# A change to a kernel

A Trainium2 kernel in raw Bass. Each change is traced through the code before it is run; then its result is given, and at the end why.

## The inputs

From the reference program:

~~~python
D_MODEL = 1024
BATCH = 1
SEQ = 1024
DEPTH = 1
DEC_BATCH = 8
DEC_SEQ = 8
PAST_LEN = 8192
PAGE_SIZE = 128
D_MIX = D_MODEL
GLA_WIDTH = D_MIX // 2
RG_WIDTH = D_MIX - GLA_WIDTH
N_GLA_HEADS = 4
GLA_DV = GLA_WIDTH // N_GLA_HEADS
GLA_DK = GLA_DV // 2
GLA_QK = N_GLA_HEADS * GLA_DK
GATE_RANK = 16
GATE_TAU = 16.0
GLA_CHUNK = 64
RG_BLOCKS = 8
RG_BLOCK_W = RG_WIDTH // RG_BLOCKS
RG_C = 8.0
CONV_W = 4
D_FF = -(-8 * D_MODEL // (3 * 256)) * 256
DN_ALPHA = (2.0 * DEPTH) ** 0.25
DN_BETA = (8.0 * DEPTH) ** -0.25
LN_EPS = 1e-5
RMS_EPS = 1e-6
IN_SIZES = (GLA_QK, GLA_QK, GLA_WIDTH, GLA_WIDTH, GATE_RANK, RG_WIDTH, RG_WIDTH)
D_IN = sum(IN_SIZES)
IN_SPLITS = tuple(int(s) for s in np.cumsum(IN_SIZES)[:-1])
kernel_name = "hymba_gla_rglru_deepnorm_step"
~~~

The reference program's inputs, by name, type and shape:

~~~text
x_prompt: float32 [1, 1024, 1024]
x_sample: float32 [8, 8, 1024]
state_gla: float32 [1, 8, 4, 64, 128]
state_rglru: float32 [1, 8, 512]
state_conv: float32 [1, 8, 3, 512]
w_in: float32 [1, 1024, 2576]
gla_w_gate: float32 [1, 16, 256]
gla_b_gate: float32 [1, 256]
gla_norm_g: float32 [1, 128]
rg_conv_w: float32 [1, 4, 512]
rg_conv_b: float32 [1, 512]
rg_w_a: float32 [1, 8, 64, 64]
rg_b_a: float32 [1, 512]
rg_w_x: float32 [1, 8, 64, 64]
rg_b_x: float32 [1, 512]
rg_lambda: float32 [1, 512]
w_out: float32 [1, 1024, 1024]
ln1_g: float32 [1, 1024]
ln1_b: float32 [1, 1024]
ffn_w_gate: float32 [1, 1024, 2816]
ffn_w_up: float32 [1, 1024, 2816]
ffn_w_down: float32 [1, 2816, 1024]
ln2_g: float32 [1, 1024]
ln2_b: float32 [1, 1024]
~~~

## The kernel

This version passes the check below. Parts that the changes do not touch are left out, as marked.

~~~python
from contextlib import ExitStack
import concourse.bass as bass
from concourse import mybir
F32 = mybir.dt.float32
F32R = mybir.dt.float32r
ACT = mybir.ActivationFunctionType
ALU = mybir.AluOpType
P = 128
D = 1024
KC = D // P
TP = 1024
NB, LS = 8, 8
TS = NB * LS
T = TP + TS
NT = -(-T // P)
CH = [(0, 3 * P), (3 * P, 3 * P), (6 * P, T - 6 * P)]
CW = CH[0][1]
F = 2816
NF = F // P
NG = NF // 2
DK, DV, CHUNK = 64, 128, 64
STEPS = TP // P
RANK = 16
ZP = 32 + RANK
COL_Q, COL_G, COL_Z, COL_XR, COL_GR = 0, 1024, 1536, 1552, 2064
ALPHA = 2.0 ** 0.25
LN_EPS, RMS_EPS = 1e-5, 1e-6
N_XR, N_QKV, N_GR, N_G, N_WO, N_FFN = 1, 5, 13, 17, 21, 29
def tokens(i):
    return i * P, min(P, T - i * P)
def chunk_of(i):
    return i // 3
def out_bank(n):
    return n % 8 if n < NT else (7, 0, 1, 2)[(n - NT) % 4]
def units(last):
    return [(j, k) for k in range(3) for j in range(2)] if last else [(j, k) for j in range(2) for k in range(3)]
def turns_after(i):
    return range(2 * i - 2, 2 * i) if 0 < i < NT - 2 else range(2 * NT - 6, 2 * NT - 2) if i == NT - 1 else ()
DOWN = (0, 1, 2, 3, 4, 5, 8, 6, 7)
LN2 = (0, 1, 2, 3, 4, 5, 6, 8, 7)
LAST_DOWN = {2: (0, 1, 2), 4: (3, 4, 5), 5: (8, 6, 7)}
LAST_ROWS = {2: [(do, i) for i in (0, 1, 2) for do in ("take", "norm")],
             4: [("take", 3), ("norm", 3), ("take", 4), ("norm", 4), ("take", 5)],
             5: [("norm", 5), ("take", 8), ("take", 6), ("norm", 6), ("norm", 8), ("take", 7), ("norm", 7)]}
LAST_NORM = {2: (0, 1, 2), 4: (3, 4), 5: (5, 6, 8, 7)}
WO_EARLY = 4
Z_AFTER = (3, 6, NT - 1)
class Steps:
    def __init__(self, eng, sem):
        self.eng, self.sem, self.base, self.k = eng, sem, 0, 0
    def __call__(self, ins):
        ins.then_inc(self.sem, 1)
        self.k += 1
        self.eng.wait_ge(self.sem, self.base + self.k)
    def enter(self, i, per):
        self.saved, self.per = self.base + self.k, per
        self.base, self.k = i * per + self.saved, 0
    def leave(self, n):
        assert self.k == self.per, (self.k, self.per)
        self.base, self.k = self.saved + n * self.per, 0
def build(nc, x_prompt, x_sample, state_gla, state_rglru, state_conv, w_in, gla_w_gate, gla_b_gate,
# ... lines 62 to 65 left out
    with ctx:
        def at(name, shape, offset, dt=F32):
            return nc.alloc_sbuf_tensor_at(name, shape, dt, offset=BASE + offset)
        def sem(name):
            return ctx.enter_context(nc.semaphore(name))
        BASE = 16512
        TB = T * 4
        R_HIGH, R_LOW = 0, 8 * TB
        R_OHS = 16 * TB
        R_X = R_OHS + NT * 4096
        R_G = R_X + 32768
        R_RING = R_G + 45056
        R_RAW = R_RING + 4 * TB
        R_CONST = R_RAW + 8192
# ... lines 80 to 83 left out
        rows = at("rows", [P, NT, D], R_OHS)
# ... lines 85 to 90 left out
        x_in = at("x_in", [P, NT, D], R_G)
# ... lines 92 to 94 left out
        def gla(name, shape, bufs=1):
            size = 4
            for s in shape[1:]:
                size *= s
            out = []
            for b in range(bufs):
                out.append(at(f"{name}{b}", shape, g_at[0]))
                g_at[0] += -(-size // 32) * 32
            return out
# ... lines 104 to 107 left out
        vt = gla("vt", [P, 4 * DV], 2)
# ... lines 109 to 140 left out
        def const(name, shape):
            size = 4
            for s in shape[1:]:
                size *= s
            out = at(name, shape, c_at[0])
            c_at[0] += -(-size // 32) * 32
            return out
# ... lines 148 to 162 left out
        res = const("res", [P, NG])
        dec = [const(f"dec{b}", [P, 2, NB]) for b in range(2)]
        dec2 = const("dec2", [P, 2])
        stats = [const(f"stats{b}", [P, 2, 6]) for b in range(2)]
        mv = [const(f"mv{b}", [P, 4]) for b in range(2)]
        wgate = at("wgate", [ZP, 2, P], R_X + 7 * TB + 1024)
        assert c_at[0] <= 229344 - BASE, c_at[0] - (229344 - BASE)
        st_in = at("st_in", [P, 4, 32], R_OHS + 8 * TB)
        st_out = at("st_out", [P, 4, 36], R_OHS + 8 * TB + 512)
        st_rows = at("st_rows", [36, 512], R_X)
        par_rows = at("par_rows", [35, P], R_X + 2048)
        ps = [ctx.enter_context(nc.psum_tensor(f"ps{b}", [P, 512], F32)) for b in range(8)]
        x_loaded = [sem(f"x_loaded{i}") for i in range(NT)]
        raw_loaded = [sem("raw_loaded0"), sem("raw_loaded1")]
        params_loaded, gw_loaded, state_loaded = sem("params_loaded"), sem("gw_loaded"), sem("state_loaded")
        gla_state_loaded, ln1_loaded, ln2_loaded = sem("gla_state_loaded"), sem("ln1_loaded"), sem("ln2_loaded")
        out_stored, states_stored = sem("out_stored"), sem("states_stored")
        ident_made, consts_made, gw_zeroed = sem("ident_made"), sem("consts_made"), sem("gw_zeroed")
        turned, turned_high, turned_low = sem("turned"), sem("turned_high"), sem("turned_low")
        w_high, w_low = sem("w_high"), sem("w_low")
        in_done, in_read = sem("in_done"), sem("in_read")
        zg_done, zg_read, soft_ready, cum_ready = sem("zg_done"), sem("zg_read"), sem("soft_ready"), sem("cum_ready")
        states_turned, states_read = sem("states_turned"), sem("states_read")
        states_back, states_rows = sem("states_back"), sem("states_rows")
        dve_step, act_step, pool_step = sem("dve_step"), sem("act_step"), sem("pool_step")
        lam_abs, lam_ready = sem("lam_abs"), sem("lam_ready")
        conv_ready, gates_done, gates_read = sem("conv_ready"), sem("gates_done"), sem("gates_read")
        decay_ready, room_ready, root_ready, h_ready = sem("decay_ready"), sem("room_ready"), sem("root_ready"), sem("h_ready")
        d_ready, exp_ready, prep_ready = sem("d_ready"), sem("exp_ready"), sem("prep_ready")
        a_done, b_done, tok_ready, sc_ready, o_ready = (sem(n) for n in ("a_done", "b_done", "tok_ready", "sc_ready", "o_ready"))
        vb_ready, kv_done, kv_read = sem("vb_ready"), sem("kv_done"), sem("kv_read")
        gx_ready, poly_ready, tanh_ready, gelu_done = (sem(n) for n in ("gx_ready", "poly_ready", "tanh_ready", "gelu_done"))
        sq_ready, ms_done, rs_ready, o_normed, sg_ready, yg_ready = (
            sem(n) for n in ("sq_ready", "ms_done", "rs_ready", "o_normed", "sg_ready", "yg_ready"))
        y_high, yr_high, y_low, y_low2 = sem("y_high"), sem("yr_high"), sem("y_low"), sem("y_low2")
        op_done, op_read = sem("op_done"), sem("op_read")
        var_ready, std_ready, ln_z, ln_scaled, ln_done = (
            sem(n) for n in ("var_ready", "std_ready", "ln_z", "ln_scaled", "ln_done"))
        ln_done_v, fold_done = sem("ln_done_v"), sem("fold_done")
        gate_done, up_done, silu_ready, hid_ready, hid_high, hid_low = (
            sem(n) for n in ("gate_done", "up_done", "silu_ready", "hid_ready", "hid_high", "hid_low"))
        down_done, down_read = sem("down_done"), sem("down_read")
# ... lines 205 to 212 left out
        def raw3(n, c=KC):
            return raw[n % 2][:, :].rearrange("p (c n) -> p c n", c=c)
        block = ctx.enter_context(nc.Block())
        @block.sync
        def _(sp):
            def x_rows(i):
                return xp_v[i * P:(i + 1) * P, :] if i < NT - 1 else xs_v
            def piece(n, slot, src, dst=None, reused=True):
                if reused:
                    sp.wait_ge(w_low, n - 1)
                sp.dma_start(raw3(slot) if dst is None else dst, src).then_inc(raw_loaded[slot % 2], 16)
            def w_in_tile(col):
                return w_in_v[:, :, bass.ds(col, P)]
            sp.dma_start(x_in[:, 0, :], x_rows(0)).then_inc(x_loaded[0], 16)
            piece(0, 0, w_in_v[:, :, COL_Z:COL_Z + RANK], raw[0][:, 0:KC * RANK].rearrange("p (c n) -> p c n", c=KC),
                  reused=False)
            for i in range(1, 4):
                sp.dma_start(x_in[:, i, :], x_rows(i)).then_inc(x_loaded[i], 16)
            piece(1, 1, w_in_tile(COL_XR), reused=False)
            for i in range(4, NT):
                w = tokens(i)[1]
                sp.dma_start(x_in[0:w, i, :], x_rows(i)).then_inc(x_loaded[i], 16)
            for n in range(2, 5):
                piece(n, n, w_in_tile(COL_XR + (n - 1) * P))
            sp.wait_ge(gw_zeroed, 1)
            for c in range(4):
                for m, w in enumerate((rg_w_a, rg_w_x)):
# ... lines 240 to 250 left out
            for j in range(2):
                piece(N_G + j, N_G + j, w_in_tile(COL_G + j * P))
            sp.wait_ge(states_rows, 1)
            sp.dma_start(conv_p[0, 0], st_rows[0:3, :]).then_inc(states_stored, 16)
            sp.dma_start(conv_s.rearrange("l b w c -> (l b w) c"), st_rows[3:27, :]).then_inc(states_stored, 16)
            sp.dma_start(rg_p[0], st_rows[27:28, :]).then_inc(states_stored, 16)
            sp.dma_start(rg_s[0], st_rows[28:36, :]).then_inc(states_stored, 16)
            for j in range(2, 4):
                piece(N_G + j, N_G + j, w_in_tile(COL_G + j * P))
            sp.wait_ge(kv_read, STEPS + 2)
            sp.dma_start(gla_p[0, 0].rearrange("(p q) d v -> (q d) p v", q=2), s_p[:, :, :]).then_inc(states_stored, 16)
            for p in range(2):
                sp.dma_start(gla_s[0, :, 2 * p:2 * p + 2].rearrange("b q d v -> (q d) b v"),
                             s_s[:, p, :, :]).then_inc(states_stored, 16)
            for m in range(8):
                q = m % 4
                piece(N_WO + m, N_WO + m, w_out_v[:, 2 * q:2 * q + 2, (m // 4) * 512:(m // 4) * 512 + 512],
                      raw3(N_WO + m, 2))
            sp.wait_ge(y_low, NT)
            sp.wait_ge(y_low2, NT)
            for i in range(NT):
                w = tokens(i)[1]
                sp.dma_start(rows[0:w, i, :], x_rows(i)).then_inc(x_loaded[i], 16)
            for j, w in enumerate((ln1_g, ln1_b)):
                sp.dma_start(ln1[:, j, :], w[0:1, :].broadcast_to([P, D])).then_inc(ln1_loaded, 16)
            def ffn_pieces(g):
                for j in range(2):
                    for m in range(2):
                        k = 3 * j + m
                        piece(g * 6 + (N_FFN + k), N_FFN + k, w_gu_v[m][:, :, bass.ds(g * 256 + j * P, P)])
                    k = 3 * j + 2
                    piece(g * 6 + (N_FFN + k), N_FFN + k, w_dn_v[bass.ds(g * 256 + j * P, P), :],
                          raw[(N_FFN + k) % 2][:, :])
            ffn_pieces(0)
            for j, w in enumerate((ln2_g, ln2_b)):
                sp.dma_start(ln2[:, j, :], w[0:1, :].broadcast_to([P, D])).then_inc(ln2_loaded, 16)
            with sp.Fori(1, NG) as g:
                ffn_pieces(g)
            for r, i in enumerate(LN2[:-1]):
                sp.wait_ge(ln_done, NT + r + 1)
                w = tokens(i)[1]
                dst = yp_v[i * P:(i + 1) * P, :] if i < NT - 1 else ys_v
                sp.dma_start(dst, rows[0:w, i, :]).then_inc(out_stored, 16)
            i = LN2[-1]
            for half, done, count in ((0, ln_done, 2 * NT), (1, ln_done_v, 1)):
                cols = slice(half * 512, half * 512 + 512)
                sp.wait_ge(done, count)
                sp.dma_start(yp_v[i * P:(i + 1) * P, cols], rows[:, i, cols]).then_inc(out_stored, 16)
            sp.wait_ge(out_stored, 16 * (NT + 1))
            sp.wait_ge(states_stored, 16 * 7)
        @block.gpsimd
        def _(pool):
# ... lines 303 to 306 left out
            pool.affine_select(out=ident[:, :], in_=ident[:, :], compare_op=ALU.is_equal, fill=0.0, base=0,
                               pattern=[[-1, P]], channel_multiplier=1).then_inc(ident_made, 1)
            def low(n, slot, dst, src):
                pool.wait_ge(w_high, n + 1)
                pool.tensor_tensor(dst[0], src, dst[1].bitcast(F32), ALU.subtract).then_inc(w_low, 1)
            def ring_low(n, slot):
                low(n, slot, (wl[slot % 2][:, :, :], wh[slot % 2][:, :, :]), raw3(slot))
            pool.dma_start(par_rows[0:16, :], rg_conv_w.rearrange("l j (c p) -> (l j c) p", p=P)).then_inc(params_loaded, 16)
            for r, src in ((16, rg_conv_b), (20, rg_b_a), (24, rg_b_x), (28, rg_lambda), (32, gla_b_gate), (34, gla_norm_g)):
                n = src.shape[1] // P
                pool.dma_start(par_rows[r:r + n, :], src.rearrange("l (c p) -> (l c) p", p=P)).then_inc(params_loaded, 16)
            for r in (0, 32):
                pool.dma_start(wgate[r:r + RANK, :, :], gla_w_gate[0].rearrange("r (a n) -> r a n", a=2)
# ... lines 320 to 348 left out
            def gelu_poly(m):
                w = CH[m % 3][1]
                pool.wait_ge(gx_ready, m + 1)
                if m >= 2:
                    pool.wait_ge(gelu_done, m - 1)
                a, b = gx[m % 2][:, 0:w], gt[m % 2][:, 0:w]
                step(pool.tensor_tensor(b, a, a, ALU.mult))
                step(pool.tensor_scalar(b, b, 0.044715, 1.0, ALU.mult, ALU.add))
                pool.tensor_tensor(b, b, a, ALU.mult).then_inc(poly_ready, 1)
# ... lines 358 to 364 left out
            def wo_low(m):
                q, b = m % 4, m // 4
                low(N_WO + m, N_WO + m, (wo_l[b][:, 2 * q:2 * q + 2, :], wo_h[b][:, 2 * q:2 * q + 2, :]),
                    raw3(N_WO + m, 2))
# ... lines 369 to 375 left out
            for m in range(WO_EARLY, 8):
                wo_low(m)
            def affine(r, i, ln, base, cols=slice(0, D)):
                w = tokens(i)[1]
                pool.wait_ge(ln_scaled, base + r + 1)
                pool.tensor_tensor(rows[0:w, i, cols], rows[0:w, i, cols], ln[0:w, 1, cols], ALU.add).then_inc(ln_done, 1)
            def ffn_low(g, k):
                j, m = k // 3, k % 3
                if m < 2:
                    low(g * 6 + (N_FFN + k), N_FFN + k, (gu_l[m][j][:, :, :], gu_h[m][j][:, :, :]), raw3(N_FFN + k))
                else:
                    low(g * 6 + (N_FFN + k), N_FFN + k, (wd_l[j][:, :], wd_h[j][:, :]), raw[(N_FFN + k) % 2][:, :])
# ... lines 388 to 404 left out
        def _(act):
            step = Steps(act, act_step)
            def turn_high(n):
                i, g = n // 2, n % 2
                t0, w = tokens(i % NT)
                act.wait_ge(turned, n + 1)
                act.activation(act_h[:, 4 * g:4 * g + 4, t0:t0 + w],
                               ps[3 + n % 4][:, :].rearrange("p (c t) -> p c t", c=4)[:, :, 0:w],
                               ACT.Copy).then_inc(turned_high, 1)
            def high(n, slot, dst, src, uses):
                act.wait_ge(raw_loaded[slot % 2], uses)
                act.activation(dst, src, ACT.Copy).then_inc(w_high, 1)
            def loads(n, slot):
                return (n - slot % 2) * 8 + 16
            def ring_high(n, slot):
                act.wait_ge(in_done, n * 3 - 3)
                high(n, slot, wh[slot % 2][:, :, :], raw3(slot), loads(n, slot))
            def read(n, k, out):
                act.wait_ge(in_done, n * 3 + (k + 1))
                act.activation(out, ps[k][:, 0:CH[k][1]], ACT.Copy).then_inc(in_read, 1)
            high(0, 0, wh[0][:, :, 0:RANK], raw[0][:, 0:KC * RANK].rearrange("p (c n) -> p c n", c=KC), 16)
            for n in range(2 * NT):
# ... lines 427 to 429 left out
            for k, (c0, cn) in enumerate(CH):
                act.wait_ge(in_done, k + 1)
                act.activation(z[:, c0:c0 + cn], ps[k][0:ZP, 0:cn], ACT.Copy).then_inc(in_read, 1)
            ring_high(2, 2)
            act.wait_ge(states_read, 1)
# ... lines 435 to 443 left out
            act.wait_ge(lam_abs, 1)
            act.activation(e0[:, :], e0[:, :], ACT.Exp, scale=-1.0).then_inc(lam_ready, 1)
            step(act.activation(soft[:, :, :], soft[:, :, :], ACT.Exp, scale=-1.0))
            act.activation(soft[:, :, :], soft[:, :, :], ACT.Ln, bias=1.0).then_inc(soft_ready, 1)
# ... lines 448 to 452 left out
            def rg_tanh(i, k):
                c0, cn = CH[k]
                if k == 0:
                    act.wait_ge(h_ready, i + 1)
                act.wait_ge(gates_done, i * 3 + (k + 1))
                act.activation(t1[:, c0:c0 + cn], ps[3][:, 0:cn], ACT.Tanh, bias=cur[:, 0:1], scale=0.5)
                act.activation(t2[:, c0:c0 + cn], ps[4][:, 0:cn], ACT.Tanh, bias=cur[:, 1:2],
                               scale=0.5).then_inc(gates_read, 1)
            def qkv_body(i, n0, dst):
                ch = i + (n0 - N_QKV) // 2
                n = i * 2 + n0
                def tile(j, k):
                    c0, cn = CH[k]
                    read(n + j, k, dst[:, bass.ds(i * 2 + j, 1), c0:c0 + cn])
# ... lines 467 to 474 left out
                act.activation(t1[:, :], t1[:, :], ACT.Exp, bias=cur[:, 3:4],
                               scale=cur[:, 3:4]).then_inc(decay_ready, 1)
                ring_high(n + 2, n0 + 2)
                tile(1, 0)
                act.wait_ge(room_ready, ch + 1)
                act.activation(tn[:, :], tn[:, :], ACT.Sqrt, scale=-1.0).then_inc(root_ready, 1)
                tile(1, 1)
                tile(1, 2)
# ... lines 483 to 488 left out
            def exps(s):
                w = tokens(s)[1]
                t0 = tokens(s)[0]
                act.wait_ge(d_ready, s + 1)
                act.activation(een[:, :, 0:w], een[:, :, 0:w], ACT.Exp, scale=1 / 16)
                act.activation(enb[:, :, 0:w], cum[:, :, t0:t0 + w], ACT.Exp, scale=-1 / 16)
                act.activation(eb[:, :, 0:w], cum[:, :, t0:t0 + w], ACT.Exp, scale=1 / 16).then_inc(exp_ready, 1)
            def to_tokens(s):
                w = tokens(s)[1]
                act.wait_ge(a_done, s + 1)
                act.activation(k2t[s % 2][0:w, :], ps[4][0:w, 0:2 * P], ACT.Copy)
                act.activation(vt[s % 2][0:w, :], ps[5][0:w, :], ACT.Copy).then_inc(tok_ready, 1)
            def gelu_tanh(m):
                w = CH[m % 3][1]
                act.wait_ge(poly_ready, m + 1)
                act.activation(gt[m % 2][:, 0:w], gt[m % 2][:, 0:w], ACT.Tanh,
                               scale=0.7978845608028654).then_inc(tanh_ready, 1)
            exps(0)
            for m in range(12):
# ... lines 508 to 512 left out
                act.wait_ge(in_done, n * 3 + k + 1)
                act.activation(gx[m % 2][:, 0:CH[k][1]], ps[k][:, 0:CH[k][1]], ACT.Copy).then_inc(gx_ready, 1)
                if k == 2:
                    ring_high(n + 2, n + 2)
# ... lines 517 to 520 left out
                if m == STEPS + 1:
                    act.wait_ge(states_back, 1)
                    act.activation(st_rows[:, :], ps[4][0:36, :], ACT.Copy).then_inc(states_rows, 1)
                if m == STEPS + 2:
                    act.wait_ge(o_ready, STEPS + 1)
                    act.activation(sq[:, :], qk[:, 0, :], ACT.Square).then_inc(sq_ready, 1)
            gelu_tanh(11)
            def wo_high(m):
                q, b = m % 4, m // 4
                n = N_WO + m
                high(n, n, wo_h[b][:, 2 * q:2 * q + 2, :], raw3(n, 2), loads(n, n))
            for h in range(4):
# ... lines 533 to 538 left out
                step(ins)
                act.activation(rs[:, :], rs[:, :], ACT.Exp, scale=-0.5).then_inc(rs_ready, 1)
                if h < 3:
                    act.activation(sq[:, :], qk[:, h + 1, :], ACT.Square).then_inc(sq_ready, 1)
# ... lines 543 to 547 left out
                for k, (c0, cn) in enumerate(CH):
# ... lines 549 to 553 left out
                    if h == 3:
                        new = range(3 * k, 3 * k + 3)
                        for i in new:
                            t0, w = tokens(i)
                            act.activation(act_h[:, 4:8, t0:t0 + w], xr[:, :, t0:t0 + w], ACT.Copy).then_inc(yr_high, 1)
                        act.wait_ge(yg_ready, u + 1)
                        for i in new:
                            t0, w = tokens(i)
                            act.activation(act_h[:, 0:4, t0:t0 + w], qk[:, :, t0:t0 + w], ACT.Copy).then_inc(y_high, 1)
                if h < 2:
                    ring_high(n + 2, n + 2)
            for m in range(WO_EARLY, 8):
                wo_high(m)
            def ln_scale(r, i, base):
                w = tokens(i)[1]
                m = mv[r % 2]
                act.wait_ge(var_ready, base + r + 1)
                act.activation(m[0:w, 1:2], m[0:w, 1:2], ACT.Sqrt).then_inc(std_ready, 1)
                act.wait_ge(std_ready, base + r + 1)
                act.wait_ge(ln_z, base + r + 1)
                for cols in (slice(0, D),) if base + r < 2 * NT - 1 else (slice(0, 512), slice(512, D)):
                    act.activation(rows[0:w, i, cols], rows[0:w, i, cols], ACT.Copy, scale=m[0:w, 1:2]).then_inc(ln_scaled, 1)
            def ffn_high(g, k):
                j, m = k // 3, k % 3
                n = g * 6 + (N_FFN + k)
                if m < 2:
                    high(n, N_FFN + k, gu_h[m][j][:, :, :], raw3(N_FFN + k), loads(n, N_FFN + k))
                else:
                    high(n, N_FFN + k, wd_h[j][:, :], raw[(N_FFN + k) % 2][:, :], loads(n, N_FFN + k))
            act.wait_ge(op_done, NT)
            for i in range(NT):
                if i == NT - 1:
                    act.wait_ge(op_done, 2 * NT)
                    ffn_high(0, 2)
# ... lines 588 to 594 left out
            def silu(g, u, k):
                cn = CH[k][1]
                act.wait_ge(gate_done, g * 6 + (u + 1))
                act.activation(sl[u % 2][:, 0:cn], ps[u % 2][:, 0:cn], ACT.Silu).then_inc(silu_ready, 1)
            def hidden_high(g, u, j, k):
                c0, cn = CH[k]
                act.wait_ge(hid_ready, g * 6 + (u + 1))
                act.activation(hid[j][:, c0:c0 + cn], hf[u % 2][:, 0:cn], ACT.Copy).then_inc(hid_high, 1)
            def ffn(g, first=False, last=False):
                for u, (j, k) in enumerate(units(last)):
                    silu(g, u, k)
# ... lines 606 to 631 left out
        def _(dve):
            step = Steps(dve, dve_step)
            def turn_low(n):
                i, g = n // 2, n % 2
                t0, w = tokens(i % NT)
                dve.wait_ge(turned_high, n + 1)
                dve.tensor_tensor(act_l[:, 4 * g:4 * g + 4, t0:t0 + w],
                                  ps[3 + n % 4][:, :].rearrange("p (c t) -> p c t", c=4)[:, :, 0:w],
                                  act_h[:, 4 * g:4 * g + 4, t0:t0 + w].bitcast(F32),
                                  ALU.subtract).then_inc(turned_low, 1)
# ... lines 642 to 678 left out
            dve.wait_ge(gw_loaded, 16 * 16)
            def sample(tile, a, b):
                return tile.rearrange("p (b t) -> p b t", b=NB)[:, :, a:b]
            def rg_conv(ch, k):
# ... lines 683 to 705 left out
            def rg_decay(ch):
                dve.wait_ge(decay_ready, ch + 1)
                step(dve.scalar_tensor_tensor(out=tn[:, :], in0=t1[:, :], scalar=1.0, in1=tn[:, :],
                                              op0=ALU.add, op1=ALU.mult))
                dve.tensor_scalar(t1[:, :], tn[:, :], -1.0, 1.0, ALU.mult, ALU.add)
                step(dve.scalar_tensor_tensor(out=tn[:, :], in0=tn[:, :], scalar=2.0, in1=tn[:, :],
                                              op0=ALU.subtract, op1=ALU.mult))
                dve.tensor_scalar(tn[:, :], tn[:, :], 0.0, None, ALU.min).then_inc(room_ready, 1)
                step(dve.scalar_tensor_tensor(out=t2[:, :], in0=t2[:, :], scalar=1.0, in1=xc[:, :],
                                              op0=ALU.add, op1=ALU.mult))
            def rg_scan(ch):
                one = bass.ds(ch, 1)
                x_t = xr[:, one, :].rearrange("p o t -> p (o t)")
                dve.tensor_copy(st_out[:, one, 0:3], xr[:, one, TP - 3:TP])
                dve.tensor_copy(st_out[:, one, 3:27].rearrange("p o (b w) -> p (o b) w", w=3), sample(x_t[:, TP:T], LS - 3, LS))
                dve.wait_ge(root_ready, ch + 1)
                step(dve.scalar_tensor_tensor(out=t2[:, :], in0=t2[:, :], scalar=0.5, in1=tn[:, :],
                                              op0=ALU.mult, op1=ALU.mult))
                first_a, first_u = sample(t1[:, TP:T], 0, 1), sample(t2[:, TP:T], 0, 1)
                h0 = st_in[:, one, 24:32].rearrange("p o (b w) -> p (o b) w", w=1)
                tmp = tn[:, 0:NB].rearrange("p (b w) -> p b w", w=1)
                step(dve.tensor_tensor(tmp, first_a, h0, ALU.mult))
                dve.tensor_tensor(first_u, first_u, tmp, ALU.add)
                step(dve.memset(first_a, 0.0))
                step(dve.tensor_tensor_scan(x_t, t1[:, :], t2[:, :], 0.0, ALU.mult, ALU.add))
                dve.tensor_copy(st_out[:, one, 27:28], xr[:, one, TP - 1:TP])
                dve.tensor_copy(st_out[:, one, 28:36].rearrange("p o (b w) -> p (o b) w", w=1),
                                sample(x_t[:, TP:T], LS - 1, LS)).then_inc(h_ready, 1)
            for k in range(3):
                rg_conv(0, k)
# ... lines 736 to 745 left out
            dve.wait_ge(h_ready, 5)
            def spread(s):
                t0, w = tokens(s)
                c = CHUNK if s < STEPS else LS
                b = cum[:, :, t0:t0 + w].rearrange("p a (n c) -> p a n c", c=c)
                dve.tensor_tensor(een[:, :, 0:w].rearrange("p a (n c) -> p a n c", c=c),
                                  b[:, :, :, c - 1:c].broadcast_to([P, 2, w // c, c]), b,
                                  ALU.subtract).then_inc(d_ready, 1)
            def prep(s):
                t0, w = tokens(s)
                b = s % 2
                c = CHUNK if s < STEPS else LS
                if s >= 2:
                    dve.wait_ge(b_done, s - 1)
                dve.wait_ge(exp_ready, s + 1)
                for q in range(2):
                    r = slice(64 * q, 64 * q + 64)
                    dve.scalar_tensor_tensor(out=qe[b][r, :, q, 0:w], in0=qk[r, 0:2, t0:t0 + w], scalar=DK ** -0.5,
                                             in1=eb[r, :, 0:w], op0=ALU.mult, op1=ALU.mult)
                dve.tensor_tensor(ke[b][:, :, 0:w], qk[:, 2:4, t0:t0 + w], enb[:, :, 0:w], ALU.mult)
                dve.tensor_copy(dec[b][:, :, 0:w // c], eb[:, :, c - 1:w:c])
                if s < STEPS:
                    dve.tensor_tensor(ka[b][:, :, :], qk[:, 2:4, t0:t0 + 64], een[:, :, 0:64], ALU.mult)
                    step(dve.tensor_tensor(k2[b][:, :, 64:128], qk[:, 2:4, t0 + 64:t0 + 128], een[:, :, 64:128], ALU.mult))
                    for q in range(2):
                        r = slice(64 * q, 64 * q + 64)
                        dve.tensor_tensor(qi[b][r, :, q, :], qe[b][r, :, q, 64:128],
                                          dec[b][r, :, 0:1].broadcast_to([64, 2, 64]), ALU.mult)
                    dve.tensor_tensor(k2[b][:, :, 0:64], ka[b][:, :, :],
                                      dec[b][:, :, 1:2].broadcast_to([P, 2, 64]), ALU.mult).then_inc(prep_ready, 1)
                else:
                    dve.tensor_tensor(k2[b][:, :, 0:w], qk[:, 2:4, t0:t0 + w], een[:, :, 0:w],
                                      ALU.mult).then_inc(prep_ready, 1)
            def mask(s):
                b = s % 2
                dve.wait_ge(a_done, s + 1)
                if s < STEPS:
                    p3 = ps[3][:, :].rearrange("p (h c) -> p h c", h=4)
                    dve.tensor_tensor(sc[b][0:64, :, :], p3[0:64, :, :],
                                      causal[0:64, :].rearrange("p (o c) -> p o c", o=1).broadcast_to([64, 4, P]), ALU.mult)
                    dve.tensor_tensor(sc[b][64:128, :, 64:128], p3[64:128, :, 64:128],
                                      causal[64:128, 64:128].rearrange("p (o c) -> p o c", o=1).broadcast_to([64, 4, 64]),
                                      ALU.mult).then_inc(sc_ready, 1)
                else:
                    dve.tensor_tensor(sc[b][0:TS, :, 0:TS], ps[3][0:TS, :].rearrange("p (h c) -> p h c", h=4)[:, :, 0:TS],
                                      smask[:, :].rearrange("p (o c) -> p o c", o=1).broadcast_to([TS, 4, TS]),
                                      ALU.mult).then_inc(sc_ready, 1)
            def take(s):
                t0, w = tokens(s)
                b = s % 2
                if s < STEPS:
                    step(dve.tensor_tensor(dec2[:, :], dec[b][:, :, 0], dec[b][:, :, 1], ALU.mult))
                dve.wait_ge(b_done, s + 1)
                dve.tensor_copy(qk[:, :, t0:t0 + w], ps[6][:, :].rearrange("p (h c) -> p h c", h=4)[:, :, 0:w]
                                ).then_inc(o_ready, 1)
                if s < STEPS:
                    for p in range(2):
# ... lines 803 to 805 left out
            def gelu(m):
                c, (c0, cn) = m // 3, CH[m % 3]
                a, b = gx[m % 2][:, 0:cn], gt[m % 2][:, 0:cn]
                dve.wait_ge(tanh_ready, m + 1)
                step(dve.scalar_tensor_tensor(out=b, in0=b, scalar=1.0, in1=a, op0=ALU.add, op1=ALU.mult))
                dve.scalar_tensor_tensor(out=xr[:, c, c0:c0 + cn], in0=b, scalar=0.5, in1=xr[:, c, c0:c0 + cn],
                                         op0=ALU.mult, op1=ALU.mult).then_inc(gelu_done, 1)
            def spread_v(h):
                if h == 0:
                    dve.wait_ge(tok_ready, STEPS + 1)
                elif h >= 2:
                    dve.wait_ge(kv_done, h - 1)
                dve.tensor_tensor(vb[h % 2][0:TS, :, :],
                                  vt[STEPS % 2][0:TS, h * DV:(h + 1) * DV].rearrange("p (o v) -> p o v", o=1).broadcast_to([TS, NB, DV]),
                                  bmask[:, :].rearrange("p (b o) -> p b o", o=1).broadcast_to([TS, NB, DV]),
                                  ALU.mult).then_inc(vb_ready, 1)
            spread(0)
            prep(0)
            def sample_state(p):
                dve.wait_ge(kv_done, 2 * p + 2)
                for e in range(NB):
                    ins = dve.scalar_tensor_tensor(
                        out=s_s[:, p, e, :], in0=s_s[:, p, e, :], scalar=dec[STEPS % 2][:, p, e:e + 1],
                        in1=ps[3 if e < 4 else 7][:, (e % 4) * DV:(e % 4 + 1) * DV], op0=ALU.mult, op1=ALU.add)
                ins.then_inc(kv_read, 1)
            for m in range(12):
                if m >= 2:
                    gelu(m - 2)
                if m + 1 <= STEPS:
                    if m:
                        dve.wait_ge(prep_ready, m + 1)
                    spread(m + 1)
                if m <= STEPS:
                    mask(m)
                if 1 <= m <= STEPS + 1:
                    take(m - 1)
                if m + 1 <= STEPS:
                    prep(m + 1)
# ... lines 844 to 861 left out
                    dve.wait_ge(sg_ready, u + 1)
                    dve.tensor_tensor(qk[:, h, c0:c0 + cn], qk[:, h, c0:c0 + cn], sg[u % 2][:, 0:cn],
                                      ALU.mult).then_inc(yg_ready, 1)
                    if h == 3:
                        for i in range(3 * k, 3 * k + 3):
                            t0, w = tokens(i)
                            dve.wait_ge(y_high, i + 1)
                            dve.tensor_tensor(act_l[:, 0:4, t0:t0 + w], qk[:, :, t0:t0 + w],
                                              act_h[:, 0:4, t0:t0 + w].bitcast(F32), ALU.subtract).then_inc(y_low, 1)
            def out_read(i, half):
                w = tokens(i)[1]
                n = half * NT + i
                dve.wait_ge(x_loaded[i], 32)
                dve.wait_ge(op_done, n + 1)
                r = rows[0:w, i, half * 512:half * 512 + 512]
                ins = dve.scalar_tensor_tensor(out=r, in0=r, scalar=ALPHA, in1=ps[out_bank(n)][0:w, :],
                                               op0=ALU.mult, op1=ALU.add)
                ins.then_inc(op_read, 1)
            def norm(r, i, base, src, ln):
                w = tokens(i)[1]
                if base + r >= 2:
                    dve.wait_ge(ln_scaled, base + r - 1)
                st, m = stats[r % 2], mv[r % 2]
                for half in range(2):
                    ins = dve.bn_stats(st[0:w, half, :], src[half])
                step(ins)
                step(dve.bn_aggr(m[0:w, 0:2], st[0:w, :, :]))
                step(dve.tensor_scalar(m[0:w, 1:2], m[0:w, 1:2], LN_EPS, None, ALU.add))
                dve.reciprocal(m[0:w, 1:2], m[0:w, 1:2]).then_inc(var_ready, 1)
                if base == 0 or i < NT - 1:
                    pieces = [(rows[0:w, i, :], rows[0:w, i, :], ln[0:w, 0, :])]
                else:
                    pieces = [(rows[0:w, i, 512 * q:512 * q + 512], src[q], ln[0:w, 0, 512 * q:512 * q + 512]) for q in range(2)]
                for out, x, g in pieces:
                    ins = dve.scalar_tensor_tensor(out=out, in0=x, scalar=m[0:w, 0:1], in1=g,
                                                   op0=ALU.subtract, op1=ALU.mult)
                ins.then_inc(ln_z, 1)
            def halves(i):
                w = tokens(i)[1]
                return [rows[0:w, i, 512 * q:512 * q + 512] for q in range(2)]
            for i in range(NT):
                out_read(i, 0)
            dve.memset(rows[TS:P, NT - 1, :], 0.0)
            dve.wait_ge(ln1_loaded, 32)
            for i in range(NT):
# ... lines 907 to 909 left out
                for n in turns_after(i):
                    turn_low(2 * NT + n)
            def down_rows(g, i):
                for half in range(2):
                    n = 2 * DOWN.index(i) + half
                    dve.wait_ge(down_done, g * (2 * NT) + (n + 1))
                    r = rows[:, i, half * 512:half * 512 + 512]
                    dve.scalar_tensor_tensor(out=r, in0=r, scalar=res[:, bass.ds(g, 1)], in1=ps[4 + n % 4][:, :],
                                             op0=ALU.mult, op1=ALU.add).then_inc(down_read, 1)
            def last_norm(i):
                dve.wait_ge(down_read, (NG - 1) * (2 * NT) + 2 * DOWN.index(i) + 2)
                if i == NT - 1:
                    dve.wait_ge(fold_done, 1)
                norm(LN2.index(i), i, NT, [ps[q][0:TS, :] for q in range(2)] if i == NT - 1 else halves(i), ln2)
            def ffn(g, first=False, last=False):
                for u, (j, k) in enumerate(units(last)):
# ... lines 926 to 929 left out
                                      ALU.mult).then_inc(hid_ready, 1)
                    dve.wait_ge(hid_high, g * 6 + (u + 1))
                    prompt = min(cn, TP - c0)
                    ins = dve.tensor_tensor(hid[j][:, T + TS + c0:T + TS + c0 + prompt], hf[u % 2][:, 0:prompt],
                                            hid[j][:, c0:c0 + prompt].bitcast(F32), ALU.subtract)
                    if prompt < cn:
                        ins = dve.tensor_tensor(hid[j][:, T:T + TS], hf[u % 2][:, prompt:cn],
                                                hid[j][:, TP:T].bitcast(F32), ALU.subtract)
                    ins.then_inc(hid_low, 1)
                    if first and u == 0:
                        turn_low(4 * NT - 2)
                        turn_low(4 * NT - 1)
                    if last and u in LAST_DOWN:
                        for do, i in LAST_ROWS[u]:
                            down_rows(g, i) if do == "take" else last_norm(i)
                if not last:
                    for i in DOWN:
                        down_rows(g, i)
            ffn(0, first=True)
            with dve.Fori(1, NG - 1) as g:
                ffn(g)
            dve.wait_ge(ln2_loaded, 32)
            ffn(NG - 1, last=True)
            dve.wait_ge(ln_scaled, 2 * NT + 1)
            half = rows[:, LN2[-1], 512:D]
            dve.tensor_tensor(half, half, ln2[:, 1, 512:D], ALU.add).then_inc(ln_done_v, 1)
        @block.tensor
        def _(pe):
            def turn(n, rows_t, w):
                g = n % 2
                if n >= 4:
                    pe.wait_ge(turned_low, n - 3)
                for c in range(4):
                    f = (4 * g + c) * P
                    ins = pe.transpose(ps[3 + n % 4][:, c * P:c * P + w], rows_t[0:w, f:f + P], ident[0:w, 0:w])
                ins.then_inc(turned, 1)
            def split_product(out, terms):
                last = len(terms) - 1
                for c, (sh, sl_, mh, ml) in enumerate(terms):
                    pe.matmul(out, sh, mh, start=(c == 0), stop=False)
                    pe.matmul(out, sh, ml, start=False, stop=False)
                    ins = pe.matmul(out, sl_, mh, start=False, stop=(c == last))
                return ins
            def project(n, slot, k, bank_read, count):
                c0, cn = CH[k]
                if k == 0:
                    pe.wait_ge(w_low, n + 1)
                pe.wait_ge(bank_read, count)
                split_product(ps[k][:, 0:cn],
                              [(wh[slot % 2][:, c, :], wl[slot % 2][:, c, :],
                                act_h[:, c, c0:c0 + cn], act_l[:, c, c0:c0 + cn]) for c in range(KC)]
                              ).then_inc(in_done, 1)
            pe.wait_ge(ident_made, 1)
            for i in range(NT):
                w = tokens(i)[1]
                pe.wait_ge(x_loaded[i], 16)
                for g in range(2):
                    turn(2 * i + g, x_in[:, i, :], w)
                if i in Z_AFTER:
                    k = Z_AFTER.index(i)
                    pe.wait_ge(turned_low, 2 * (3 * k + 3))
                    c0, cn = CH[k]
                    if k == 0:
                        pe.wait_ge(w_low, 1)
                    for c in range(KC):
                        pe.matmul(ps[k][0:ZP, 0:cn], wh[0][:, c, 0:ZP], act_h[:, c, c0:c0 + cn], start=(c == 0), stop=False)
                        ins = pe.matmul(ps[k][0:ZP, 0:cn], wh[0][:, c, 0:ZP], act_l[:, c, c0:c0 + cn],
                                        start=False, stop=(c == KC - 1))
                    ins.then_inc(in_done, 1)
            pe.wait_ge(state_loaded, 32)
# ... lines 1000 to 1019 left out
            def gates(ch, k):
                c0, cn = CH[k]
                pe.wait_ge(conv_ready, ch * 3 + (k + 1))
                if k:
                    pe.wait_ge(gates_read, ch * 3 + k)
                pe.matmul(ps[3][:, 0:cn], gw[:, 0, :], xc[:, c0:c0 + cn], start=True, stop=True)
                pe.matmul(ps[4][:, 0:cn], gw[:, 1, :], xc[:, c0:c0 + cn], start=True, stop=True).then_inc(gates_done, 1)
# ... lines 1027 to 1033 left out
            def scores(s):
                t0, w = tokens(s)
                b = s % 2
                if s:
                    pe.wait_ge(tok_ready, s)
                for h in range(4):
                    pe.transpose(ps[5][0:w, h * DV:(h + 1) * DV], v[:, h, t0:t0 + w], ident[:, :])
                pe.wait_ge(prep_ready, s + 1)
                if s:
                    pe.wait_ge(sc_ready, s)
                p3 = ps[3][:, :].rearrange("p (h c) -> p h c", h=4)
                for p in range(2):
# ... lines 1046 to 1053 left out
                for p in range(2):
                    ins = pe.transpose(ps[4][0:w, p * P:(p + 1) * P], k2[b][:, p, 0:w], ident[:, :])
                ins.then_inc(a_done, 1)
            def attend(s):
                w = tokens(s)[1]
                b = s % 2
                pe.wait_ge(sc_ready, s + 1)
                pe.wait_ge(tok_ready, s + 1)
                if s:
                    pe.wait_ge(o_ready, s)
                    pe.wait_ge(kv_read, s)
                if s == STEPS:
# ... lines 1066 to 1080 left out
                if s < STEPS:
                    for h in range(4):
                        p, q = h // 2, h % 2
                        ins = pe.matmul(ps[7][64 * q:64 * q + 64, p * DV:(p + 1) * DV],
                                        k2t[b][:, h * DK:(h + 1) * DK], vt[b][:, h * DV:(h + 1) * DV],
                                        start=True, stop=True)
                ins.then_inc(b_done, 1)
            def sample_kv(h):
                p, q = h // 2, h % 2
                pe.wait_ge(vb_ready, h + 1)
                if h == 2:
                    pe.wait_ge(kv_read, STEPS + 1)
                for e, bank in enumerate((3, 7)):
                    ins = pe.matmul(ps[bank][64 * q:64 * q + 64, :], k2t[STEPS % 2][0:TS, h * DK:(h + 1) * DK],
                                    vb[h % 2][0:TS, 4 * e:4 * e + 4, :], start=True, stop=True)
                ins.then_inc(kv_done, 1)
# ... lines 1097 to 1113 left out
            def mean_square(h):
                pe.wait_ge(sq_ready, h + 1)
                if h:
                    pe.wait_ge(rs_ready, h)
                for k, (c0, cn) in enumerate(CH):
                    pe.matmul(ps[3 + k][:, 0:cn], ones[:, :], sq[:, c0:c0 + cn], start=True, stop=True
                              ).then_inc(ms_done, 1)
# ... lines 1121 to 1132 left out
            for half in range(2):
                pe.wait_ge(w_low, N_WO + 4 * half + 4)
                for i in range(NT):
# ... lines 1136 to 1144 left out
                    elif n >= NT:
                        pe.wait_ge(op_read, NT if n < NT + 4 else n - 3)
                    split_product(ps[out_bank(n)][0:w, :],
                                  [(act_h[:, c, t0:t0 + w], act_l[:, c, t0:t0 + w], wo_h[half][:, c, :], wo_l[half][:, c, :])
# ... lines 1149 to 1213 left out
_INS = ["x_prompt", "x_sample", "state_gla", "state_rglru", "state_conv", "w_in", "gla_w_gate", "gla_b_gate",
        "gla_norm_g", "rg_conv_w", "rg_conv_b", "rg_w_a", "rg_b_a", "rg_w_x", "rg_b_x", "rg_lambda", "w_out",
        "ln1_g", "ln1_b", "ffn_w_gate", "ffn_w_up", "ffn_w_down", "ln2_g", "ln2_b"]
_OUTS = [(1, 1024, 1024), (8, 8, 1024), (1, 1, 4, 64, 128), (1, 1, 512), (1, 1, 3, 512),
         (1, 8, 4, 64, 128), (1, 8, 512), (1, 8, 3, 512)]
def kernel(**inputs):
# ... lines 1220 to 1224 left out
    for name in _INS:
        a = _np.ascontiguousarray(inputs[name])
        arrays[f"in_{name}"] = a
        args.append(nc.dram_tensor(f"in_{name}", a.shape, mybir.dt.from_np(a.dtype), kind="ExternalInput").ap())
    for i, shape in enumerate(_OUTS):
        args.append(nc.dram_tensor(f"out_{i}", shape, F32, kind="ExternalOutput").ap())
# ... lines 1231 to 1234 left out
~~~

## The check

Each version is built for the chip and then run in the instruction-level simulator with its race detector on. The run must end, and the outputs must be finite and agree with the reference within bounds. A version can fail by a data race, a semaphore race, a deadlock, NaN or inf, wrong values, a read of memory that it has not written, or a refusal by the build. The simulator fills memory that was never written with NaN and refuses most reads of bytes that still belong to an earlier tile.

## Change 1, to the kernel above

~~~diff
--- before.py
+++ after.py
@@ -39,9 +39,6 @@
 DOWN = (0, 1, 2, 3, 4, 5, 8, 6, 7)
 LN2 = (0, 1, 2, 3, 4, 5, 6, 8, 7)
 LAST_DOWN = {2: (0, 1, 2), 4: (3, 4, 5), 5: (8, 6, 7)}
-LAST_ROWS = {2: [(do, i) for i in (0, 1, 2) for do in ("take", "norm")],
-             4: [("take", 3), ("norm", 3), ("take", 4), ("norm", 4), ("take", 5)],
-             5: [("norm", 5), ("take", 8), ("take", 6), ("norm", 6), ("norm", 8), ("take", 7), ("norm", 7)]}
 LAST_NORM = {2: (0, 1, 2), 4: (3, 4), 5: (5, 6, 8, 7)}
 WO_EARLY = 4
 Z_AFTER = (3, 6, NT - 1)
@@ -172,6 +169,7 @@
         st_rows = at("st_rows", [36, 512], R_X)
         par_rows = at("par_rows", [35, P], R_X + 2048)
         ps = [ctx.enter_context(nc.psum_tensor(f"ps{b}", [P, 512], F32)) for b in range(8)]
+        x_half_loaded = sem("x_half_loaded")
         x_loaded = [sem(f"x_loaded{i}") for i in range(NT)]
         raw_loaded = [sem("raw_loaded0"), sem("raw_loaded1")]
         params_loaded, gw_loaded, state_loaded = sem("params_loaded"), sem("gw_loaded"), sem("state_loaded")
@@ -189,7 +187,8 @@
         conv_ready, gates_done, gates_read = sem("conv_ready"), sem("gates_done"), sem("gates_read")
         decay_ready, room_ready, root_ready, h_ready = sem("decay_ready"), sem("room_ready"), sem("root_ready"), sem("h_ready")
         d_ready, exp_ready, prep_ready = sem("d_ready"), sem("exp_ready"), sem("prep_ready")
-        a_done, b_done, tok_ready, sc_ready, o_ready = (sem(n) for n in ("a_done", "b_done", "tok_ready", "sc_ready", "o_ready"))
+        a_done, b_done, tok_ready, sc_ready, o_ready = (
+            sem(n) for n in ("a_done", "b_done", "tok_ready", "sc_ready", "o_ready"))
         vb_ready, kv_done, kv_read = sem("vb_ready"), sem("kv_done"), sem("kv_read")
         gx_ready, poly_ready, tanh_ready, gelu_done = (sem(n) for n in ("gx_ready", "poly_ready", "tanh_ready", "gelu_done"))
         sq_ready, ms_done, rs_ready, o_normed, sg_ready, yg_ready = (
@@ -223,7 +222,8 @@
                 sp.dma_start(raw3(slot) if dst is None else dst, src).then_inc(raw_loaded[slot % 2], 16)
             def w_in_tile(col):
                 return w_in_v[:, :, bass.ds(col, P)]
-            sp.dma_start(x_in[:, 0, :], x_rows(0)).then_inc(x_loaded[0], 16)
+            sp.dma_start(x_in[:, 0, 0:512], x_rows(0)[:, 0:512]).then_inc(x_half_loaded, 16)
+            sp.dma_start(x_in[:, 0, 512:D], x_rows(0)[:, 512:D]).then_inc(x_loaded[0], 16)
             piece(0, 0, w_in_v[:, :, COL_Z:COL_Z + RANK], raw[0][:, 0:KC * RANK].rearrange("p (c n) -> p c n", c=KC),
                   reused=False)
             for i in range(1, 4):
@@ -572,7 +572,8 @@
                 act.wait_ge(std_ready, base + r + 1)
                 act.wait_ge(ln_z, base + r + 1)
                 for cols in (slice(0, D),) if base + r < 2 * NT - 1 else (slice(0, 512), slice(512, D)):
-                    act.activation(rows[0:w, i, cols], rows[0:w, i, cols], ACT.Copy, scale=m[0:w, 1:2]).then_inc(ln_scaled, 1)
+                    act.activation(rows[0:w, i, cols], rows[0:w, i, cols], ACT.Copy,
+                                   scale=m[0:w, 1:2]).then_inc(ln_scaled, 1)
             def ffn_high(g, k):
                 j, m = k // 3, k % 3
                 n = g * 6 + (N_FFN + k)
@@ -717,7 +718,8 @@
                 one = bass.ds(ch, 1)
                 x_t = xr[:, one, :].rearrange("p o t -> p (o t)")
                 dve.tensor_copy(st_out[:, one, 0:3], xr[:, one, TP - 3:TP])
-                dve.tensor_copy(st_out[:, one, 3:27].rearrange("p o (b w) -> p (o b) w", w=3), sample(x_t[:, TP:T], LS - 3, LS))
+                dve.tensor_copy(st_out[:, one, 3:27].rearrange("p o (b w) -> p (o b) w", w=3),
+                                sample(x_t[:, TP:T], LS - 3, LS))
                 dve.wait_ge(root_ready, ch + 1)
                 step(dve.scalar_tensor_tensor(out=t2[:, :], in0=t2[:, :], scalar=0.5, in1=tn[:, :],
                                               op0=ALU.mult, op1=ALU.mult))
@@ -816,11 +818,10 @@
                 elif h >= 2:
                     dve.wait_ge(kv_done, h - 1)
                 dve.tensor_tensor(vb[h % 2][0:TS, :, :],
-                                  vt[STEPS % 2][0:TS, h * DV:(h + 1) * DV].rearrange("p (o v) -> p o v", o=1).broadcast_to([TS, NB, DV]),
+                                  vt[STEPS % 2][0:TS, h * DV:(h + 1) * DV].rearrange("p (o v) -> p o v", o=1)
+                                  .broadcast_to([TS, NB, DV]),
                                   bmask[:, :].rearrange("p (b o) -> p b o", o=1).broadcast_to([TS, NB, DV]),
                                   ALU.mult).then_inc(vb_ready, 1)
-            spread(0)
-            prep(0)
             def sample_state(p):
                 dve.wait_ge(kv_done, 2 * p + 2)
                 for e in range(NB):
@@ -828,6 +829,8 @@
                         out=s_s[:, p, e, :], in0=s_s[:, p, e, :], scalar=dec[STEPS % 2][:, p, e:e + 1],
                         in1=ps[3 if e < 4 else 7][:, (e % 4) * DV:(e % 4 + 1) * DV], op0=ALU.mult, op1=ALU.add)
                 ins.then_inc(kv_read, 1)
+            spread(0)
+            prep(0)
             for m in range(12):
                 if m >= 2:
                     gelu(m - 2)
@@ -891,7 +894,8 @@
                 if base == 0 or i < NT - 1:
                     pieces = [(rows[0:w, i, :], rows[0:w, i, :], ln[0:w, 0, :])]
                 else:
-                    pieces = [(rows[0:w, i, 512 * q:512 * q + 512], src[q], ln[0:w, 0, 512 * q:512 * q + 512]) for q in range(2)]
+                    pieces = [(rows[0:w, i, 512 * q:512 * q + 512], src[q], ln[0:w, 0, 512 * q:512 * q + 512])
+                              for q in range(2)]
                 for out, x, g in pieces:
                     ins = dve.scalar_tensor_tensor(out=out, in0=x, scalar=m[0:w, 0:1], in1=g,
                                                    op0=ALU.subtract, op1=ALU.mult)
@@ -939,9 +943,23 @@
                     if first and u == 0:
                         turn_low(4 * NT - 2)
                         turn_low(4 * NT - 1)
-                    if last and u in LAST_DOWN:
-                        for do, i in LAST_ROWS[u]:
-                            down_rows(g, i) if do == "take" else last_norm(i)
+                    if last and u == 2:
+                        for i in (0, 1, 2):
+                            down_rows(g, i)
+                            last_norm(i)
+                    if last and u == 4:
+                        for i in (3, 4):
+                            down_rows(g, i)
+                            last_norm(i)
+                        down_rows(g, 5)
+                    if last and u == 5:
+                        last_norm(5)
+                        down_rows(g, 8)
+                        down_rows(g, 6)
+                        last_norm(6)
+                        last_norm(8)
+                        down_rows(g, 7)
+                        last_norm(7)
                 if not last:
                     for i in DOWN:
                         down_rows(g, i)
@@ -982,8 +1000,11 @@
             pe.wait_ge(ident_made, 1)
             for i in range(NT):
                 w = tokens(i)[1]
-                pe.wait_ge(x_loaded[i], 16)
                 for g in range(2):
+                    if i == 0 and g == 0:
+                        pe.wait_ge(x_half_loaded, 16)
+                    else:
+                        pe.wait_ge(x_loaded[i], 16)
                     turn(2 * i + g, x_in[:, i, :], w)
                 if i in Z_AFTER:
                     k = Z_AFTER.index(i)
~~~

### Trace

1. The hunks, in the diff's order.
 - Constants: `LAST_ROWS` is deleted. `LAST_DOWN` and `LAST_NORM` stay.
 - Semaphores: `x_half_loaded = sem("x_half_loaded")` is added before the `x_loaded` list.
 - The `a_done ... o_ready` tuple is rewrapped.
 - Sync queue: the one load of `x_in[:, 0, :]` becomes two loads, columns 0:512 on `x_half_loaded` and 512:D on `x_loaded[0]`, each +16.
 - ScalarE `ln_scale`: rewrapped.
 - VectorE `rg_scan`: the copy into `st_out[:, one, 3:27]` is rewrapped.
 - VectorE `spread_v`: `.broadcast_to` goes on a new line. `spread(0)` and `prep(0)` move below `def sample_state`.
 - VectorE `norm`: the `pieces` list is rewrapped.
 - VectorE `ffn`: the loop over `LAST_ROWS[u]` becomes three explicit blocks for u of 2, 4 and 5.
 - TensorE: the wait on `x_loaded[i]` moves inside `for g in range(2)`, and for i = 0, g = 0 it becomes a wait on `x_half_loaded`.

2. Do the two transposes of row tile 0 read only what their waits cover? `turn(n, rows_t, w)` has `g = n % 2` and `f = (4 * g + c) * P`, and reads `rows_t[0:w, f:f + P]`. For n = 0, g = 0: f = 0, 128, 256, 384, so columns 0 to 511. For n = 1, g = 1: f = 512, 640, 768, 896, so columns 512 to 1023. The first DMA writes exactly 0:512 and the second exactly 512:1024, on all 128 partitions, and w = 128. The g = 0 wait needs `x_half_loaded` at 16 and the g = 1 wait needs `x_loaded[0]` at 16. The Trainium skill's DMA page says that only the full 16 means all the data has landed. Each wait asks for that full count on a semaphore carrying one DMA so far. The reads are covered.

3. Could the two loads finish out of order and satisfy the wrong wait? Two DMAs on one queue are not ordered in completion. They increment different semaphores, so an early finish of the second half cannot raise `x_half_loaded`. With one shared semaphore there would be a mixed count; here there is not. TensorE executes in program order, so n = 0 waits on its own half first, whichever lands first.

4. Does `x_loaded[0]` still reach the later threshold? Increments: +16 from the second half, then +16 from `sp.dma_start(rows[0:w, i, :], x_rows(i)).then_inc(x_loaded[i], 16)`, giving 32. `out_read` waits `dve.wait_ge(x_loaded[i], 32)`. For i = 0 the sum is 16 + 16 = 32, as required; had both halves used `x_loaded[0]`, the sum would be 48 and the wait could pass early. For i = 4 and i = 8 nothing changes: 16 then 32. The reload is issued after `sp.wait_ge(y_low, NT)`, long after TensorE's wait for 16, because y_low follows from the projections. The increment to 32 cannot mix with the first wait.

5. Does the first half stay ordered before later reuse of its bytes? `x_in` is at R_G and is reused by the `gla` buffers and others. TensorE's g = 0 transposes come after the `x_half_loaded` wait, and `turned` 1 comes from the last of them. Any later writer ordered behind the transposes of tile 0 is therefore behind both DMAs. That is the same release point as when one DMA filled the tile. The allocation lines behind R_G are partly left out, but neither the offset nor the extent of `x_in` changed.

6. The waits for i from 1 to 8. i = 1: g = 0 waits 16 on `x_loaded[1]`, and g = 1 repeats a wait already true. i = 8: w = 64, load `x_in[0:w, i, :]`, same waits. `Z_AFTER` sits outside the g loop, with `turned_low` thresholds of 6, 12, 18 for k = 0, 1, 2. At i = 3, eight turns have been issued; 6 is reachable. Repeated waits add no increments. No cycle arises: the two DMAs are the first instructions of the sync queue and wait on nothing.

7. Is the split load legal? Source `x_rows(0)[:, 0:512]` is 128 rows of 512 fp32, matching `x_in[:, 0, 0:512]`; each run is 2048 bytes with dim 0 as partitions. There are 128 rows, hence 16 engines, and far fewer than 65,535 descriptors. Both shapes are [128, 512] for `512:D` with D = 1024 as well. fp32 to fp32 needs no cast.

8. Semaphore room: one more. The printed declarations total roughly a hundred, against the 256 per NeuronCore in the Trainium skill's overview. The name is not used by another one, and no SBUF or PSUM is added. Creation order shifts indices only.

9. Does the explicit order for the last group equal `LAST_ROWS`? For u = 2 the comprehension has i outer and do inner: take 0, norm 0, take 1, norm 1, take 2, norm 2. The new loop over (0, 1, 2) gives the same. For u = 4: take 3, norm 3, take 4, norm 4, take 5; new: loop (3, 4), then `down_rows(g, 5)`. For u = 5: norm 5, take 8, take 6, norm 6, norm 8, take 7, norm 7; new lines give the same seven in that order.

10. Do the counts agree with it? `DOWN` is 0..5, 8, 6, 7, and takes follow it, so `down_done` thresholds rise 1 to 18. Norms go 5, 6, 8, 7, matching LN2 and the `LAST_NORM` that the other engine keeps. `last_norm(8)` still waits `fold_done`. Nothing is added or lost. For u = 0, 1, 3 no block fires, just as `u in LAST_DOWN` was false. A remaining use of `LAST_ROWS` would stop the build; no printed line has one. The tail of `ffn` on ScalarE and the TensorE `down` part are partly left out, so this is not shown fully. `LAST_NORM` and `LAST_DOWN` exist for those.

11. Does moving `spread(0)` and `prep(0)` alter the stream? `def sample_state` emits nothing when defined. Its body emits only when called. So `spread(0)` and `prep(0)` are still emitted after `dve.wait_ge(h_ready, 5)` and before `for m in range(12)`. The first `d_ready` still feeds `exps(0)` on ScalarE. No instruction moved.

12. The rewraps. `.rearrange(...)` followed by `.broadcast_to([TS, NB, DV])` on the next line is inside the call's parentheses, so it parses as one chain. The `pieces` list, the `ACT.Copy` call and the tuple are enclosed too; operands are unchanged.

13. Weighing. The only real change in the machine's stream is the split load plus the relocated waits. The riskiest new access is TensorE's transpose of `x_in[:, 0, 0:512]` before the other half has landed; it is closed by `pe.wait_ge(x_half_loaded, 16)` together with `f = (4 * g + c) * P`. The 32 count in `out_read` stays exact. The remaining doubt is an unseen use of the removed name. The forecast is a pass.

Verdict before the run: it passes the check (chance of passing: 96 in 100).

### Result

The version passed the check.

## Why change 1 passed

A near version failed with a semaphore race:

~~~text
SemaphoreRace: PE (I-2933) waits for semaphore $100 x_loaded0 >= 16, which can be met by SP (I-157) (incremented it to 16) and also by SP (I-158) (incremented it to 32): on hardware the wait may pass after either.
~~~

From that version to this one:

~~~diff
--- before.py
+++ after.py
@@ -170,4 +170,5 @@
         par_rows = at("par_rows", [35, P], R_X + 2048)
         ps = [ctx.enter_context(nc.psum_tensor(f"ps{b}", [P, 512], F32)) for b in range(8)]
+        x_half_loaded = sem("x_half_loaded")
         x_loaded = [sem(f"x_loaded{i}") for i in range(NT)]
         raw_loaded = [sem("raw_loaded0"), sem("raw_loaded1")]
@@ -222,5 +223,5 @@
             def w_in_tile(col):
                 return w_in_v[:, :, bass.ds(col, P)]
-            sp.dma_start(x_in[:, 0, 0:512], x_rows(0)[:, 0:512]).then_inc(x_loaded[0], 16)
+            sp.dma_start(x_in[:, 0, 0:512], x_rows(0)[:, 0:512]).then_inc(x_half_loaded, 16)
             sp.dma_start(x_in[:, 0, 512:D], x_rows(0)[:, 512:D]).then_inc(x_loaded[0], 16)
             piece(0, 0, w_in_v[:, :, COL_Z:COL_Z + RANK], raw[0][:, 0:KC * RANK].rearrange("p (c n) -> p c n", c=KC),
@@ -874,5 +875,5 @@
                 w = tokens(i)[1]
                 n = half * NT + i
-                dve.wait_ge(x_loaded[i], 32 if i else 48)
+                dve.wait_ge(x_loaded[i], 32)
                 dve.wait_ge(op_done, n + 1)
                 r = rows[0:w, i, half * 512:half * 512 + 512]
@@ -1001,5 +1002,8 @@
                 w = tokens(i)[1]
                 for g in range(2):
-                    pe.wait_ge(x_loaded[i], 16 * (g + 1) if i == 0 else 16)
+                    if i == 0 and g == 0:
+                        pe.wait_ge(x_half_loaded, 16)
+                    else:
+                        pe.wait_ge(x_loaded[i], 16)
                     turn(2 * i + g, x_in[:, i, :], w)
                 if i in Z_AFTER:
~~~

The most fragile place is TensorE's first wait on row tile 0. Its load is now two DMAs in flight together. Transpose group g = 0 needs only columns 0:512, and g = 1 needs 512:1024, because `f = (4 * g + c) * P`. The line that keeps this right is `sp.dma_start(x_in[:, 0, 0:512], ...).then_inc(x_half_loaded, 16)`, paired with `pe.wait_ge(x_half_loaded, 16)`: one increment, one meaning.

The near version put both halves on `x_loaded[0]` and waited for `16 * (g + 1)`. Its message names PE (I-2933) waiting for `x_loaded0 >= 16`, which SP (I-157) or SP (I-158) can meet. The message states the rule: a wait that different increments can meet may pass after either. The Trainium skill's DMA page gives the chip's reason: engines finish independently, so two DMAs in flight on one semaphore can fill the count before the first has landed.

The separate semaphore also leaves `x_loaded[0]` with one +16 for the first load and one for the reload into `rows`, so `dve.wait_ge(x_loaded[i], 32)` is exact without the `32 if i else 48` case. The reload cannot meet the early wait for 16: it is issued only after `sp.wait_ge(y_low, NT)`. The explicit blocks for u of 2, 4 and 5 emit the order of `LAST_ROWS`.

The trace in hindsight. The forecast was right. Steps 2 to 4 decided it: they match the columns to the waits, keep the two halves on different semaphores, and recount 16 + 16 = 32 for `out_read`. Step 3 named the danger of one shared semaphore, which the near version's message confirms. Step 5 rested partly on left-out lines for what reuses the bytes of `x_in`, and step 10 on left-out parts of `ffn` and the down phase. The pass settles the doubt of steps 10 and 13 about a remaining use of `LAST_ROWS`: the version built. It also shows that the checker reported no race on the reuse of `x_in`.

To carry over. When one load is split into two DMAs whose consumers start separately, check that the wait for the first part counts on a semaphore the second part cannot raise, unless the second part's increment is ordered after that wait or after the first part's increment, and recount every later threshold on the old semaphore.
